# A change to a kernel

A Trainium2 kernel in raw Bass. Each change is traced through the code before it is run; then its result is given, and at the end why.

## The inputs

From the reference program:

~~~python
D_MODEL = 1024
BATCH = 1
SEQ = 512
DEPTH = 1
CHUNK = 64
N_META = 16
PAD = CHUNK - N_META
A_KDIM = 128
A_HEADS = D_MODEL // A_KDIM
A_FDIM = A_HEADS * A_KDIM
A_WIDTH = D_MODEL // 2
A_VDIM = A_WIDTH // A_HEADS
POOL_WINDOWS = (2, 4, 8, 16)
B_GROUPS = 4
B_WIDTH = D_MODEL // 2
B_GDIM = B_WIDTH // B_GROUPS
N_BRANCH = 2
SPLITS = (A_FDIM, 2 * A_FDIM, 2 * A_FDIM + A_WIDTH, 2 * A_FDIM + 2 * A_WIDTH,
          2 * A_FDIM + 2 * A_WIDTH + B_WIDTH, 2 * A_FDIM + 2 * A_WIDTH + B_WIDTH + D_MODEL)
IN_COLS = 2 * A_FDIM + 2 * A_WIDTH + B_WIDTH + N_BRANCH * D_MODEL
D_FF = ((8 * D_MODEL // 3 + 127) // 128) * 128
CONV_W = 3
EPS = 1e-6
BLOCK_Q = 128
RMS_EPS = 1e-6
MLA_HEADS = 16
MLA_Q_RANK = 256
MLA_KV_RANK = 128
MLA_NOPE_DIM = 64
MLA_ROPE_DIM = 32
MLA_V_DIM = 64
MLA_WIDTH = MLA_HEADS * MLA_V_DIM
MLA_SCALE = 1.0 / math.sqrt(MLA_NOPE_DIM + MLA_ROPE_DIM)
ROPE_THETA = 10000.0
FOX_HEADS = 16
FOX_HEAD_DIM = 64
FOX_WIDTH = FOX_HEADS * FOX_HEAD_DIM
def setup_inputs(seed=0):
    out = dict(first_inputs(seed))
    for name, value in second_inputs(seed + 1).items():
        if name != "x":
            out[name + "_2"] = value
    return out
def setup_inputs(seed=0):
    import zlib
    import numpy as np
    out = dict(_drawn_inputs(seed))
    spreads = {}
    factors = {'b_f': 8.0, 'conv_b': 7.901}
    for name, (base, spread) in spreads.items():
        noise = np.random.default_rng([zlib.crc32(name.encode()), seed]).standard_normal(out[name].shape)
        drawn = base * np.exp(spread * noise) if base else spread * noise
        out[name] = __import__('jax').numpy.asarray(drawn.astype(out[name].dtype))
    for name, factor in factors.items():
        out[name] = (out[name] * factor).astype(out[name].dtype)
    return out
~~~

## The kernel

This version passes the check below. Parts that the changes do not touch are left out, as marked.

~~~python
from contextlib import ExitStack
import numpy as np
import concourse.bass as bass
from concourse import mybir
F32 = mybir.dt.float32
F32R = mybir.dt.float32r
BF16 = mybir.dt.bfloat16
U8 = mybir.dt.uint8
ALU = mybir.AluOpType
ACT = mybir.ActivationFunctionType
AX = mybir.AxisListType
P = 128
D = 1024
KT = D // P
NM = 16
SEQ = 512
# ... lines 17 to 20 left out
D_FF = 2816
FT = D_FF // P
POOL_WINDOWS = (2, 4, 8, 16)
PADC = 16
# ... lines 25 to 30 stand in the diff
QW = NOPE + ROPE
DV = 64
QB = SEQ // P
# ... lines 34 to 74 left out
        self.unit, self.col, self.kt, self.x, self.k0 = unit, col, kt, x, k0
        self.mode, self.slot, self.first, self.last, self.name = mode, slot, first, last, name
class Plan:
    def __init__(self):
        self.units = []
        self.pieces = []
        self.tile = {}
        self.unit_end = []
# ... lines 83 to 98 stand in the diff
            self.tile[name] = [slot, 0, self.uses[slot]]
            self.uses[slot] += 1
# ... lines 101 to 106 stand in the diff
    def two(names, w, col0, x, kt=KT, mode="full"):
# ... lines 108 to 123 left out
    for j in range(2):
# ... lines 125 to 133 stand in the diff
            pl.piece(("pool", g), pl.pool_unit, 128 * g, 1, "pd", slot=(n + 1) % 2, k0=g)
# ... lines 135 to 153 left out
        for i, (k0, kt) in enumerate(((0, 8), (8, 8), (16, 6))):
# ... lines 155 to 163 left out
    for i, name in enumerate((("ckv", 0), ("kpe", 0))):
# ... lines 165 to 173 stand in the diff
    for hd in range(HEADS):
        pl.piece(("mq", hd), pl.uq[hd // 8], 128 * (hd % 8), 2, "cq", "real", slot=0)
# ... lines 176 to 184 left out
    order = [("xq", 0), ("xk", 0)]
    for x in range(1, KT):
        order += [("xq", x), ("xk", x)]
    for kind, x in order:
# ... lines 189 to 204 left out
def build_program(nc: bass.Bass, a, out):
    pl = make_plan()
    NU = len(pl.units)
    ctx = ExitStack()
    with ctx:
        def at(name, shape, dt, offset):
            size = int(np.prod(shape[1:])) * {F32: 4, F32R: 4, BF16: 2, U8: 1}[dt]
            return nc.alloc_sbuf_tensor_at(name, shape, dt, offset=offset), offset + size
        def sem(name):
# ... lines 214 to 228 stand in the diff
        pair1, o = at("pair1", [P, P], F32, o)
# ... lines 230 to 235 left out
        A = (o + 31) // 32 * 32
        B = A + KT * T * 4
        C = B + 2 * KT * T * 4
        hT, _ = at("hT", [P, KT, T], F32, A)
        mix, _ = at("mix", [P, KT, T], F32, A)
        omla, _ = at("omla", [P, KT, SEQ], F32, A)
        zhi, e = at("zhi", [P, KT, T], F32R, B)
        zlo, _ = at("zlo", [P, KT, T], F32R, e)
# ... lines 244 to 260 left out
        AVOFF = e
# ... lines 262 to 265 left out
        og, e = at("og", [P, 4, T], F32, e)
        pin, e = at("pin", [P, 4, T + PADC], F32, e)
# ... lines 268 to 276 left out
        pp = [at(f"pp{i}", [P, T + PADC], F32, GOFF + i * (T + PADC) * 4)[0] for i in range(2)]
# ... lines 278 to 284 stand in the diff
        ga2, _ = at("ga2", [P, 4, T], F32, C)
        ga = lambda k: pin[:, k, 0:T] if k < 4 else ga2[:, k - 4, :]
        oahi, e2 = at("oahi", [P, 4, T], F32R, C + 10240)
        oalo, e2 = at("oalo", [P, 4, T], F32R, e2)
        hT2, _ = at("hT2", [P, KT, T], F32, AVOFF)
# ... lines 290 to 314 left out
        r1, _ = at("r1", [P, SEQ], F32, N0)
        r1l, _ = at("r1l", [P, SEQ], F32, C + 2 * FT * SEQ * 4)
        r2t, _ = at("r2t", [P, SEQ], F32, C + (2 * FT + 1) * SEQ * 4)
        htok, e = at("htok", [P, QB, D], F32, C)
        vtok, e = at("vtok", [P, 5, D], F32, e)
        YOFF = e
# ... lines 321 to 335 left out
        fgt, _ = at("fgt", [64, 2, T], F32, N0)
# ... lines 337 to 347 left out
        e2 = YOFF + 2 * (1344 + 14 * P) * 4
        fq = [at(f"fq{i}", [P, SEQ], F32, e2 + i * SEQ * 4)[0] for i in range(2)]
        fk, e2 = at("fk", [P, T], F32, e2 + 2 * SEQ * 4)
        assert e2 <= MIXOFF
        mtok, _ = at("mtok", [P, QB, D], F32, C + 16384)
        fjunk, _ = at("fjunk", [P, 4, QB, 256], F32, YOFF)
        gpost, _ = at("gpost", [P, D], F32, C + 32768)
# ... lines 355 to 358 left out
        fsum, g12 = small[:, 96:112], small[:, 112:120]
# ... lines 360 to 367 stand in the diff
# ... lines 368 to 382 left out
        spilled, h_back = sem("spilled"), sem("h_back")
        mix_ready, mix2_ready = sem("mix_ready"), sem("mix2_ready")
        mixhi_ready, mixz_ready = sem("mixhi_ready"), sem("mixz_ready")
# ... lines 386 to 422 left out
        mla, fox = Attn("mla_"), Attn("fox_")
# ... lines 424 to 440 left out
        order = [(("v", j), []) for j in range(4)] + [(n, []) for n in (("q", 0), ("q", 1), ("f", 0), ("f", 1))]
        qf_tiles = [[("q", 2 * p), ("q", 2 * p + 1), ("f", 2 * p), ("f", 2 * p + 1)] for p in range(4)]
        beside = (qf_tiles[1] + [("pin", g) for g in range(4)], qf_tiles[2] + [("og", g) for g in range(4)],
                  qf_tiles[3] + [("g", 0, k) for k in range(4)],
                  [("g", 0, k) for k in range(4, 8)] + [("g", 1, k) for k in range(4)])
        for p, tiles in enumerate(beside):
            for i, n in enumerate(tiles):
# ... lines 448 to 452 left out
                order.append((n, steps))
# ... lines 454 to 459 stand in the diff
# ... lines 460 to 479 left out
        def _(sp):
            sp.dma_start(xm[:, :], a["meta_tokens"]).then_inc(x_in, 16)
            for cols in (slice(0, D // 2), slice(D // 2, D)):
# ... lines 483 to 497 stand in the diff
                        dst = raw[s][:, :].rearrange("p (k h c) -> p k h c", k=2, h=8)
                        hs = slice(part[1], part[1] + 8)
                        for k in range(2):
# ... lines 501 to 507 stand in the diff
                        src = a["w_pool"][0].rearrange("g c d -> c g d")
                        dst = raw[s][:, 0:512].rearrange("p (g d) -> p g d", g=4)
                    else:
# ... lines 511 to 517 stand in the diff
            trig_at = next(p.unit for p in pl.pieces if p.name == ("dn", 6)) + 2
            gpost_at = next(p.unit for p in pl.pieces if p.name == ("hy", 1, 6))
# ... lines 520 to 552 left out
                    sp.wait_ge(pe_mark, pl.tile[("dn", 7)][1])
# ... lines 554 to 559 left out
        def _(pool):
# ... lines 561 to 568 left out
# ... lines 569 to 591 stand in the diff
            X = {"z": (zhi, zlo), "ob": (obhi, oblo), "oa": (oahi, oalo), "g": (ghi, glo), "cq": (cqhi, cqlo),
                 "y": (yhi, ylo), "mx": (zhi, zlo)}
            at_piece = [0]
            def gemm_pair(names, x_wait):
                parts = [gemm_steps(name) for name in names]
# ... lines 597 to 599 left out
                for ins in ends:
                    ins.then_inc(pe_mark, 1)
            def gemm(name, x_wait=None):
                step = gemm_steps(name)
                p = pl.pieces[at_piece[0] - 1]
                for k in range(p.kt):
                    if x_wait is not None:
                        pe.wait_ge(x_wait, p.k0 + k + 1)
                    ins = step(k)
                ins.then_inc(pe_mark, 1)
            def gemm_steps(name):
                p = pl.pieces[at_piece[0]]
                assert p.name == name, (p.name, name)
# ... lines 613 to 624 stand in the diff
                        last = p.last and k == p.kt - 1 and w == 1
                        if p.mode == "values":
                            t0, _ = chunk(p.k0)
# ... lines 628 to 852 left out
            tile_freed(pe, ("dn", 6))
            tile_freed(pe, ("dn", 7))
# ... lines 855 to 926 left out
            def attention(A, project, between):
                for h in range(HEADS + 2):
                    project(h)
                    if h < HEADS:
                        scores(A, h, 0)
                        scores(A, h, 1)
                    if h >= 2:
                        weigh(A, h - 2)
                    between(h)
                    for i in range(4):
                        if 1 <= h <= HEADS:
                            turn(A, h - 1, i)
                        if h < HEADS and i < 2:
                            scores(A, h, i + 2)
# ... lines 941 to 973 left out
            def fox_project(h):
                if h == 0:
                    gemm(("xq", 0))
                    gemm(("xk", 0))
                    gemm(("xq", 1))
# ... lines 979 to 982 left out
            pe.wait_ge(acc_free[1], pl.tile[("xv", KT - 1)][2] + 1)
# ... lines 984 to 996 left out
        def _(act):
            steps, table = [0], [None]
            def A_(out_, in_, func, **kw):
                if func in (ACT.Silu, ACT.Sigmoid):
                    table[0] = func
                assert func not in (ACT.Exp, ACT.Ln) or table[0] == "log_exp"
                return nc.scalar.activation(out_, in_, func, **kw)
# ... lines 1004 to 1007 left out
            def tick(ins):
                steps[0] += 1
# ... lines 1010 to 1015 stand in the diff
# ... lines 1016 to 1028 left out
            def norm_hi(n, k):
                act.wait_ge(n.zt_ready, k + 1)
                A_(n.dst(k)[0], n.ztb[k % 2][:, :], ACT.Copy).then_inc(n.zhi_ready, 1)
            for k in range(KT):
                act.wait_ge(h_copied, k + 2)
                norm_sq(norm1, k)
# ... lines 1035 to 1043 stand in the diff
                    log_exp()
# ... lines 1045 to 1076 left out
            for name, hooks in order:
# ... lines 1078 to 1103 left out
                elif kind == "pool":
                    A_(halves(obhi[:, h, :]), src, ACT.Copy, scale=col("pscale", h)).then_inc(obhi_ready, 1)
# ... lines 1106 to 1112 left out
                else:
# ... lines 1114 to 1119 stand in the diff
            log_exp()
            for t in range(4):
# ... lines 1122 to 1127 left out
                act.wait_ge(on_ready, t + 1)
# ... lines 1129 to 1141 stand in the diff
            for k in range(KT):
                norm_hi(norm2, k)
            for j in range(FT // 2):
                for k in (2 * j, 2 * j + 1):
                    tile_done(act, ("u", k))
# ... lines 1147 to 1161 stand in the diff
                A_((qb[k % 2] if k else sumb)[:, :], hT[:, k, NM:T], ACT.Square, scale=col("final", k)).then_inc(fsq, 1)
# ... lines 1163 to 1194 left out
            for k in range(2):
                compressed(k, ("cq", k))
# ... lines 1197 to 1202 stand in the diff
            h_out(4, 5)
# ... lines 1204 to 1215 left out
            tick(A_(f1, f1, ACT.Exp, scale=-1.0))
# ... lines 1217 to 1222 stand in the diff
                    act.wait_ge(mla.s_done, 4 * (x - 1))
                tile_free(A_(halves(kh[x % 2][0:NOPE, :]), acc_full(("mk", x), slice(0, NOPE)), ACT.Copy), ("mk", x))
            def attention(A, project, ahead, after):
                log_exp()
                for h in range(HEADS + 2):
                    project(h)
                    for i in range(4):
                        if h < HEADS:
                            if h >= 2 and i == 0:
                                act.wait_ge(A.g_turned, 4 * (h - 1))
                            act.wait_ge(A.m_ready, 4 * h + i + 1)
                            s = 4 * (h % 2) + i
                            dst = Pm[h % 2][:, ATT_OFF[i]:ATT_OFF[i] + ATT_N[i]]
                            dst = halves(dst) if i == 3 else dst
                            A_(dst, s_view(i), ACT.Exp, bias=negmax[:, s:s + 1],
                               accum_out=rowsum[:, s:s + 1]).then_inc(A.p_exp, 1)
                        if i == 1:
                            ahead(h)
                        if h >= 2 and i == 1:
                            x, r = h - 2, 64 * (h % 2)
                            act.wait_ge(A.o_done, x + 1)
                            A_(omla[r:r + 64, x // 2, :], PS[r:r + 64, 7, :], ACT.Copy).then_inc(A.o_ready, 1)
                        if 1 <= h <= HEADS and i in (1, 3):
                            x, g = h - 1, i - 1
                            act.wait_ge(A.g_turned, 4 * x + g + 1)
                            if x >= 2:
                                act.wait_ge(A.o_done, x - 1)
                            rows, n = (NM, 512) if g == 0 else (P, 384)
                            A_(PT[x % 2][0:rows, G_COL[g]:G_COL[g] + n], PS[0:rows, 2, 0:n], ACT.Copy)\
                                .then_inc(A.pt_a, 1)
                        if i == 2:
                            after(h)
            def mla_project(h):
# ... lines 1256 to 1261 stand in the diff
            attention(mla, mla_project, lambda h: None, mla_after)
            def gated(kind, A, b):
                act.wait_ge(A.o_ready, HEADS)
                for k in range(KT):
                    tile_done(act, (kind, k))
                    if k >= 2:
                        act.wait_ge(ygt, KT * b + k - 1)
# ... lines 1269 to 1274 stand in the diff
                    if k >= 2:
# ... lines 1276 to 1281 stand in the diff
                tile_done(act, ("xv", k))
# ... lines 1283 to 1288 stand in the diff
                    act.wait_ge(fox_lo, 3 * (2 * x - 2))
                tile_free(A_(fq[x % 2][:, :], acc_real(("xq", x)), ACT.Copy, scale=FOX_SCALE), ("xq", x))
            def fk_out(x):
                tile_done(act, ("xk", x))
                if x:
                    act.wait_ge(fox_lo, 3 * 2 * x)
                tile_free(A_(halves(fk[:, :]), acc_full(("xk", x)), ACT.Copy), ("xk", x))
            def split_hi(h):
# ... lines 1297 to 1300 left out
                tile_freed(act, ("xq", h // 2))
                tile_freed(act, ("xk", h // 2))
                q = fq[h // 2 % 2]
                A_(xqa[i][r, :], q[r, :], ACT.Copy).then_inc(fox_hi, 1)
                A_(xka[i][r, :], fk[r, :], ACT.Copy).then_inc(fox_hi, 1)
                A_(xqb[i][r, :], q[r, :], ACT.Copy).then_inc(fox_hi, 1)
                A_(xka[i][o, :], fk[r, :], ACT.Copy).then_inc(fox_hi, 1)
            def fox_project(h):
                if h == 0:
                    act.wait_ge(xv_turned, KT)
# ... lines 1311 to 1317 stand in the diff
            def fox_after(h):
# ... lines 1319 to 1324 left out
            tile_done(act, ("hg", 1, 7))
            for k in range(KT):
                act.wait_ge(mix2_ready, k + 1)
                A_(zhi[:, k, 0:SEQ], mix2[:, k, :], ACT.Copy).then_inc(fmixhi, 1)
            log_exp()
            for j in range(4):
                for i in range(QB):
                    n = ("fin", j, i)
# ... lines 1333 to 1338 stand in the diff
                        tick(A_(v, v, ACT.Ln, scale=1.0 / D, bias=epst))
# ... lines 1340 to 1342 left out
        def _(dve):
            V = nc.vector
            steps = [0]
            def tick(ins):
                steps[0] += 1
# ... lines 1348 to 1353 stand in the diff
                    if k > 1:
# ... lines 1355 to 1395 left out
            def norm_zt(n, k):
                if k == 0:
                    dve.wait_ge(n.rb_ready, 1)
                V.scalar_tensor_tensor(out=n.ztb[k % 2][:, :], in0=n.src(k), scalar=col(n.gain, k),
                                       in1=n.rbb[:, :], op0=ALU.mult, op1=ALU.mult).then_inc(n.zt_ready, 1)
            def norm_lo(n, k):
                dve.wait_ge(n.zhi_ready, k + 1)
                h_, l_ = n.dst(k)
                V.tensor_tensor(l_, n.ztb[k % 2][:, :], h_.bitcast(F32), ALU.subtract).then_inc(n.z_ready, 1)
            def norm_split(n):
                for k in range(n.K + 1):
                    if k < n.K:
                        if k >= 2:
                            dve.wait_ge(n.z_ready, k - 1)
# ... lines 1410 to 1416 stand in the diff
# ... lines 1417 to 1539 left out
                tile_freed(dve, ("pin", g))
# ... lines 1541 to 1568 left out
            for idx, (name, hooks) in enumerate(order):
# ... lines 1570 to 1577 left out
                if kind == "f":
# ... lines 1579 to 1584 left out
                    V.tensor_scalar(k_, f, -1.0, 1.0, ALU.mult, ALU.add).then_inc(f_ready, 1)
                    dve.wait_ge(ln_ready, h + 1)
                    V.tensor_tensor_scan(f, rmask[:, :], f, 0.0, ALU.mult, ALU.add).then_inc(a_ready, 1)
                if name == ("q", 5):
                    dve.wait_ge(spilled, 16)
# ... lines 1590 to 1592 left out
                elif kind == "og" and 1 <= h <= 2:
# ... lines 1594 to 1603 stand in the diff
                                            in1=E[1][:, t % 2, :], op0=ALU.mult, op1=ALU.mult))
                settle()
                V.tensor_tensor(oT[:, t, :], oT[:, t, :], og[:, t, :], ALU.mult).then_inc(on_ready, 1)
# ... lines 1607 to 1612 stand in the diff
                tile_freed(dve, ("g", 1, k))
                if k >= 2:
                    dve.wait_ge(mix_ready, k - 1)
# ... lines 1616 to 1629 stand in the diff
# ... lines 1630 to 1635 left out
            for j in range(FT // 2):
                for k in (2 * j, 2 * j + 1):
# ... lines 1638 to 1640 left out
                        tile_freed(dve, ("vv", k - 2))
                    tick(V.tensor_scalar(c, u[:, NM:T], col("convw", 2 * FT + k), col("convb", k), ALU.mult, ALU.add))
                    settle()
                    tick(V.scalar_tensor_tensor(out=c, in0=u[:, NM - 1:T - 1], scalar=col("convw", FT + k), in1=c,
                                                op0=ALU.mult, op1=ALU.add))
# ... lines 1646 to 1651 stand in the diff
# ... lines 1652 to 1655 left out
                for k in (2 * j, 2 * j + 1):
# ... lines 1657 to 1662 stand in the diff
                for x, (sq_, acc) in enumerate(((qa, suma), (qb, sumb))):
                    dve.wait_ge(fsq, 2 * k + x + 1)
                    if k > 1:
# ... lines 1666 to 1675 stand in the diff
# ... lines 1676 to 1701 left out
            for k in range(KT + 1):
                if k < KT:
# ... lines 1704 to 1707 left out
                    V.scalar_tensor_tensor(out=nzt[k % 2][:, NM:T], in0=hT[:, k, NM:T], scalar=g12[:, k:k + 1],
                                           in1=nrb[:, NM:T], op0=ALU.mult, op1=ALU.mult).then_inc(h1_z, 1)
                if k:
                    dve.wait_ge(h1_hi, k)
                    V.tensor_tensor(zlo[:, k - 1, NM:T], nzt[(k - 1) % 2][:, NM:T], zhi[:, k - 1, NM:T].bitcast(F32),
                                    ALU.subtract).then_inc(h1_lo, 1)
            dve.wait_ge(r1_ready, 1)
# ... lines 1715 to 1720 stand in the diff
# ... lines 1721 to 1735 left out
            for i in range(5):
                for j in range(2):
                    n = ("mv", i, j)
# ... lines 1739 to 1744 stand in the diff
                    for i in range(4):
                        if h < HEADS:
                            dve.wait_ge(A.s_done, 4 * h + i + 1)
                            s = 4 * (h % 2) + i
                            V.tensor_reduce(negmax[:, s:s + 1], s_view(i), AX.XY if i == 3 else AX.X, ALU.max,
                                            negate=True).then_inc(A.m_ready, 1)
                        if i == 1:
                            between(h)
                        if 1 <= h <= HEADS and i >= 2:
                            x, g = h - 1, 2 * i - 3
                            dve.wait_ge(A.g_turned, 4 * x + g + 1)
                            if x >= 2:
                                dve.wait_ge(A.o_done, x - 1)
                            n = 512 if g == 1 else 384
                            V.tensor_copy(PT[x % 2][:, G_COL[g]:G_COL[g] + n], PS[:, 3, 0:n]).then_inc(A.pt_v, 1)
                    if h < HEADS:
                        dve.wait_ge(A.p_exp, 4 * h + 4)
                        s = 4 * (h % 2)
                        tick(V.reciprocal(rinv, rowsum[:, s:s + 4]))
                        settle()
                        for i in range(4):
                            t = Pm[h % 2][:, ATT_OFF[i]:ATT_OFF[i] + ATT_N[i]]
                            ins = V.tensor_scalar(t, t, rinv[:, i:i + 1], None, ALU.mult)
                            if i < 3:
                                tick(ins)
                        ins.then_inc(A.p_ready, 1)
# ... lines 1771 to 1790 left out
# ... lines 1791 to 1796 stand in the diff
# ... lines 1797 to 1802 left out
            def gated(kind, A, b):
                dve.wait_ge(A.o_ready, HEADS)
                for k in range(KT):
# ... lines 1806 to 1808 left out
                    V.tensor_tensor(nzt[k % 2][:, 0:SEQ], omla[:, k, :], nsq[k % 2][:, 0:SEQ], ALU.mult).then_inc(ygt, 1)
# ... lines 1810 to 1817 stand in the diff
# ... lines 1818 to 1821 left out
                    if b:
# ... lines 1823 to 1832 stand in the diff
                tick(V.tensor_copy(xkb[i][o, :], nch[o, :].bitcast(F32)))
            settle()
            def split_lo(h):
                i, r = h % 2, slice(64 * (h % 2), 64 * (h % 2) + 64)
                o = slice(64 - r.start, 128 - r.start)
                dve.wait_ge(fox_hi, 4 * (h + 1))
                q = fq[h // 2 % 2]
# ... lines 1840 to 1846 stand in the diff
# ... lines 1847 to 1852 left out
            for j in range(4):
                cols = slice(256 * j, 256 * (j + 1))
                for i in range(QB):
                    n = ("fin", j, i)
                    dve.wait_ge(fin_sq, QB * j + i + 1)
# ... lines 1858 to 1863 stand in the diff
                        V.scalar_tensor_tensor(out=mtok[:, i, :], in0=mtok[:, i, :], scalar=ssum[:, i:i + 1],
                                               in1=htok[:, i, :], op0=ALU.mult, op1=ALU.add).then_inc(fin_out, 1)
# ... lines 1866 to 1881 left out
~~~

## The check

Each version is built for the chip and then run in the instruction-level simulator with its race detector on. The run must end, and the outputs must be finite and agree with the reference within bounds. A version can fail by a data race, a semaphore race, a deadlock, NaN or inf, wrong values, a read of memory that it has not written, or a refusal by the build. The simulator fills memory that was never written with NaN and refuses most reads of bytes that still belong to an earlier tile.

## Change 1, to the kernel above

~~~diff
--- before.py
+++ after.py
@@ -25,6 +25,7 @@
 CH = 128
 LEVELS = 7
 MASKC = 64 * (LEVELS + 1)
+RING = 3
 HEADS = 16
 ROPE = 32
 NOPE = 64
@@ -83,16 +84,19 @@
         self.uses = [0, 0]
         self.slot, self.before = [], []
         self.last, self.next_slot = {}, 0
+        self.turn = []
+        self.unit_of = {}
     def unit(self, parts, kt, cols, own_place=False):
         self.units.append((parts, kt, cols))
         self.unit_end.append(0)
-        self.before.append(self.last.get(self.next_slot))
-        self.slot.append(self.next_slot)
         if own_place:
-            self.before[-1] = None
+            self.before.append(None)
+            self.slot.append(RING)
         else:
+            self.before.append(self.last.get(self.next_slot))
+            self.slot.append(self.next_slot)
             self.last[self.next_slot] = len(self.units) - 1
-            self.next_slot = 1 - self.next_slot
+            self.next_slot = (self.next_slot + 1) % RING
         return len(self.units) - 1
     def piece(self, name, unit, col, kt, x, mode="full", slot=0, k0=0, first=True, last=True):
         if first:
@@ -101,6 +105,7 @@
         self.pieces.append(Piece(unit, col, kt, x, k0, mode, slot, first, last, name))
         self.tile[name][1] = len(self.pieces)
         self.unit_end[unit] = len(self.pieces)
+        self.unit_of.setdefault(name, []).append(unit)
 def make_plan():
     pl = Plan()
     n = 0
@@ -125,9 +130,10 @@
         pair("pin", B_IN, j)
     pair("q", A_Q, 2)
     pair("f", A_F, 2)
-    pl.pool_unit = pl.unit([("w_pool", 0, 0, 512, 0)], 1, 512, own_place=True)
     for j in range(2):
         u = pl.unit([("w_in", 0, A_OG + 256 * j, 256, 0)], KT, 256)
+        if j == 0:
+            pl.pool_unit = pl.unit([("w_pool", 0, 0, 512, 0)], 1, 512, own_place=True)
         for m in range(2):
             g = 2 * j + m
             pl.piece(("og", g), u, 128 * m, KT, "z", slot=n % 2)
@@ -165,9 +171,8 @@
         pl.piece(name, u, 128 * i, KT, "z", "full", slot=n % 2)
         n += 1
     pl.ukv = pl.unit([("w_ukv_2", 0, 0, 2048, 0)], 1, 2048)
-    pl.uq = [pl.unit([("w_uq", 0)], 2, 1024)]
-    pl.next_slot = 1 - pl.next_slot
-    pl.uq.append(pl.unit([("w_uq", 8)], 2, 1024))
+    pl.uq = [pl.unit([("w_uq", 8 * i)], 2, 1024) for i in range(2)]
+    pl.next_slot = pl.slot[pl.uq[0]]
     for i in range(5):
         for j in range(2):
             pl.piece(("mv", i, j), pl.ukv, j, 1, "ckv", "values", slot=j, k0=i)
@@ -214,15 +219,13 @@
             return ctx.enter_context(nc.semaphore(name))
         o = 16512
         raw, hi, lo = [], [], []
-        for i in range(2):
-            t, o = at(f"raw{i}", [P, 2048], F32, o)
+        for i in range(RING):
+            t, _ = at(f"raw{i}", [P, 2048], F32, o)
             raw.append(t)
-        for i in range(2):
+            t, o = at(f"wlo{i}", [P, 2048], F32R, o)
+            lo.append(t)
             t, o = at(f"whi{i}", [P, 2048], F32R, o)
             hi.append(t)
-        for i in range(2):
-            t, o = at(f"wlo{i}", [P, 2048], F32R, o)
-            lo.append(t)
         prm, o = at("prm", [P, 256], F32, o)
         ident, o = at("ident", [P, P], F32, o)
         ones, o = at("ones", [P, P], F32, o)
@@ -278,7 +281,11 @@
         P1_END = GOFF + 4 * T * 4 + 256
         assert P1_END <= nc.sbuf_usable_end, (P1_END, nc.sbuf_usable_end)
         wphi, e2 = at("wphi", [P, 512], F32R, A)
+        wpraw, _ = at("wpraw", [P, 512], F32, e2)
         wplo, e2 = at("wplo", [P, 512], F32R, e2)
+        raw.append(wpraw)
+        hi.append(wphi)
+        lo.append(wplo)
         pdhi = [at(f"pdhi{i}", [P, T], F32R, e2 + i * T * 4)[0] for i in range(2)]
         pdlo = [at(f"pdlo{i}", [P, T], F32R, e2 + (2 + i) * T * 4)[0] for i in range(2)]
         assert e2 + 4 * T * 4 <= B
@@ -360,8 +367,12 @@
         def col(name, k):
             r = ROWS[name][0]
             return prm[:, r + k:r + k + 1]
-        w_landed = [sem(f"w_landed{i}") for i in range(2)]
-        w_split = sem("w_split")
+        w_landed = [sem(f"w_landed{i}") for i in range(RING + 1)]
+        w_hi, w_lo = sem("w_hi"), sem("w_lo")
+        landed_at, n_landed = [], [0] * (RING + 1)
+        for parts, s_ in zip((x[0] for x in pl.units), pl.slot):
+            n_landed[s_] += 16 * sum(6 if x[0] == "w_uq" else 1 for x in parts)
+            landed_at.append(n_landed[s_])
         pe_mark = sem("pe_mark")
         acc_free = [sem(f"acc_free{i}") for i in range(2)]
         act_step, dve_step = sem("act_step"), sem("dve_step")
@@ -454,6 +465,23 @@
                 if n[0] == "og":
                     order.append((("pool", n[1]), []))
         order.append((("y", 0, 0), [(3, 9)]))
+        def U(name, i=0):
+            return pl.unit_of[name][i]
+        seq = [U(n) for n in (("v", 0), ("v", 2), ("q", 0), ("f", 0), ("q", 2), ("f", 2), ("pin", 0), ("pin", 2), ("q", 4),
+                              ("f", 4), ("og", 0), ("og", 2), ("q", 6), ("f", 6), ("g", 0, 0), ("g", 0, 2), ("g", 0, 4),
+                              ("g", 0, 6), ("g", 1, 0), ("g", 1, 2), ("y", 0, 0), ("y", 0, 2))]
+        by_unit = {}
+        for n, _ in order:
+            if n[0] != "pool":
+                by_unit.setdefault(U(n), []).append(n)
+        first_of, end_of = {}, {}
+        for u, ahead in zip(seq, seq[2:]):
+            more = (ahead, pl.pool_unit) if ahead == U(("og", 0)) else (ahead,)
+            first_of[by_unit[u][0]] = more
+            end_of[by_unit[u][-1]] = more
+        MZ_AT = {10: (U(("mz", 0)),), 16: (U(("mz", 2)),), 17: (U(("mz", 4)),)}
+        XU_AT = {1: (U(("xk", 2)),), 3: (U(("xq", 4)),), 5: (U(("xk", 4)),), 7: (U(("xq", 6)),), 9: (U(("xk", 6)),),
+                 11: (U(("xz", 0)),), 13: (U(("xz", 2)),), 15: (U(("xz", 4)),)}
         ROW_LOADS = (("norm1_g", 0, "norm1"), ("lb_logits", 0, "lb0"), ("b_f", 0, "bf"), ("head_norm_g", 0, "head"),
                      ("pool_scale", 0, "pscale"), ("norm2_g", 0, "norm2"), ("final_norm_g", 0, "final"),
                      ("pre_norm_g_2", 0, "pre"), ("mla_q_norm_g_2", 0, "qn"), ("mla_kv_norm_g_2", 0, "kvn"),
@@ -483,15 +511,16 @@
                 for i in range(QB):
                     sp.dma_start(xt[:, i, cols], a["x"][0, P * i:P * (i + 1), cols])\
                       .then_inc(x_in if cols.start == 0 else x2_in, 16)
-            landed = [0, 0]
             def dram(name):
                 t = a[name]
                 return t if len(t.shape) == 2 else t.rearrange("l k n -> (l k) n")
             def load(u):
                 parts, kt, cols = pl.units[u]
-                s = u % 2
-                if u >= 2:
-                    sp.wait_ge(w_split, 2 * (u - 1))
+                s = pl.slot[u]
+                if pl.before[u] is not None:
+                    sp.wait_ge(pe_mark, pl.unit_end[pl.before[u]])
+                if u == pl.pool_unit:
+                    sp.wait_ge(spilled, 16)
                 for part in parts:
                     if part[0] == "w_uq":
                         src = a["w_uq_2"][0].rearrange("(k p) (h c) -> p k h c", p=P, c=QW)
@@ -501,7 +530,6 @@
                             for d0, s0, n in ((0, 0, QW), (96, NOPE + 16, 16), (112, NOPE, 16)):
                                 sp.dma_start(dst[:, k, :, d0:d0 + n], src[:, k, hs, s0:s0 + n])\
                                   .then_inc(w_landed[s], 16)
-                                landed[s] += 16
                         continue
                     name, row0, col0, n, d0 = part
                     if name == "w_pool":
@@ -511,7 +539,6 @@
                         src = dram(name)[row0:row0 + kt * P, col0:col0 + n].rearrange("(k p) c -> p k c", p=P)
                         dst = raw[s][:, 0:kt * cols].rearrange("p (k c) -> p k c", k=kt)[:, :, d0:d0 + n]
                     sp.dma_start(dst, src).then_inc(w_landed[s], 16)
-                    landed[s] += 16
             spill_at = 3
             back_at = next(p.unit for p in pl.pieces if p.name == ("y", 1, 0))
             meta_at = next(p.unit for p in pl.pieces if p.name == ("dn", 0)) + 1
@@ -569,23 +596,6 @@
             pool.wait_ge(const_ready, 5)
             nc.gpsimd.memset(pair1[64:P, 64:P], 1.0).then_inc(const_ready, 1)
             pool.wait_ge(const_ready, 6)
-            landed = [0, 0]
-            for u in range(NU):
-                parts, kt, cols = pl.units[u]
-                s, n = u % 2, kt * cols
-                landed[s] += 16 * sum(6 if p[0] == "w_uq" else 1 for p in parts)
-                pool.wait_ge(w_landed[s], landed[s])
-                if pl.before[u] is not None:
-                    pool.wait_ge(pe_mark, pl.unit_end[pl.before[u]])
-                hi_, lo_ = hi[pl.slot[u]], lo[pl.slot[u]]
-                if u == pl.pool_unit:
-                    pool.wait_ge(spilled, 16)
-                    hi_, lo_ = wphi, wplo
-                nc.gpsimd.tensor_scalar(hi_[:, 0:n], raw[s][:, 0:n], 1.0, 1.0, ALU.mult, ALU.mult)\
-                  .then_inc(w_split, 1)
-                pool.wait_ge(w_split, 2 * u + 1)
-                nc.gpsimd.tensor_tensor(lo_[:, 0:n], raw[s][:, 0:n], hi_[:, 0:n].bitcast(F32), ALU.subtract)\
-                  .then_inc(w_split, 1)
         @block.tensor
         def _(pe):
             mm, tr = nc.tensor.matmul, nc.tensor.transpose
@@ -613,12 +623,12 @@
                 at_piece[0] += 1
                 parts, kt, cols = pl.units[p.unit]
                 s = pl.slot[p.unit]
-                pe.wait_ge(w_split, 2 * p.unit + 2)
+                pe.wait_ge(w_lo, p.unit + 1)
                 slot, _, uses = pl.tile[name]
                 if p.first and uses:
                     pe.wait_ge(acc_free[slot], uses)
                 W = [t[:, 0:kt * cols].rearrange("p (k c) -> p k c", k=kt)
-                     for t in ((wphi, wplo) if p.x == "pd" else (hi[s], lo[s]))]
+                     for t in (hi[s], lo[s])]
                 def step(k):
                     for w, x in ((0, 0), (0, 1), (1, 0)):
                         first = p.first and k == 0 and w == 0 and x == 0
@@ -1010,6 +1020,12 @@
                 ins.then_inc(act_step, 1)
             def settle():
                 act.wait_ge(act_step, steps[0])
+            def w_high(*units):
+                for u in units:
+                    _, kt, cols = pl.units[u]
+                    s_ = pl.slot[u]
+                    act.wait_ge(w_landed[s_], landed_at[u])
+                    A_(hi[s_][:, 0:kt * cols], raw[s_][:, 0:kt * cols], ACT.Copy).then_inc(w_hi, 1)
             def norm_sq(n, k):
                 dst = n.sqb[k % 2]
                 if n.summed:
@@ -1035,9 +1051,11 @@
             log_exp()
             act.wait_ge(lb_sub, 1)
             A_(lbe, lbt, ACT.Exp).then_inc(lb_exp, 1)
+            w_high(0)
             norm_rb(norm1)
             for k in range(KT):
                 norm_hi(norm1, k)
+            w_high(1)
             def rec_step(p, i):
                 b = 9 * p
                 def level_exp(x):
@@ -1114,6 +1132,8 @@
                     tile_free(A_(halves(pin[:, h, PADC:]), src, ACT.Copy), name)
                 if hooks and hooks[-1][1] == 0:
                     rec_after(hooks[-1][0])
+                w_high(*first_of.get(name, ()))
+            w_high(U(("y", 0, 4)), U(("y", 0, 6)))
             act.wait_ge(o_copied, 20)
             for t in range(2):
                 A_(E[0][:, t, :], oT[:, t, :], ACT.Square).then_inc(osq, 1)
@@ -1129,13 +1149,19 @@
                 A_(oahi[:, t, :], oT[:, t, :], ACT.Copy).then_inc(oahi_ready, 1)
                 if t < 2:
                     A_(E[0][:, t, :], oT[:, t + 2, :], ACT.Square).then_inc(osq, 1)
+                w_high((U(("g", 1, 4)), U(("g", 1, 6)), U(("y", 1, 0)), U(("y", 1, 2)))[t])
             for k in range(4, KT):
                 tile_done(act, ("g", 1, k))
                 tile_free(A_(halves(ga(k)), acc_full(("g", 1, k)), ACT.Sigmoid), ("g", 1, k))
+            w_high(U(("y", 1, 4)), U(("y", 1, 6)))
             for k in range(KT):
                 act.wait_ge(mix_ready, k + 1)
                 A_(zhi[:, k, :], mix[:, k, :], ACT.Copy).then_inc(mixhi_ready, 1)
-            for k in range(KT):
+                if k in (4, 6):
+                    w_high(U(("out", k - 4)))
+            for k in range(KT):
+                if k % 2 == 0:
+                    w_high((U(("out", 4)), U(("out", 6)), U(("u", 0)), U(("vv", 0)))[k // 2])
                 tile_freed(act, ("out", k))
                 norm_sq(norm2, k)
             norm_rb(norm2)
@@ -1147,15 +1173,22 @@
                     if k >= 2:
                         act.wait_ge(c_ready, k - 1)
                     tile_free(A_(halves(ub[k % 2][:, :]), acc_full(("u", k)), ACT.Copy), ("u", k))
+                    if k % 2 == 0:
+                        w_high(U(("u", k + 2)) if k + 2 < FT else U(("dn", 0)))
                 for k in (2 * j, 2 * j + 1):
                     act.wait_ge(c_ready, k + 1)
                     A_(cb[k % 2][:, :], cb[k % 2][:, :], ACT.Silu).then_inc(silu_ready, 1)
+                w_high(U(("vv", 2 * j + 2)) if 2 * j + 2 < FT else U(("dn", 0), 1))
                 for k in (2 * j, 2 * j + 1):
                     tile_freed(act, ("vv", k))
                     A_(ghi[:, k, :], gt[k % 2][:, :], ACT.Copy).then_inc(ghi_ready, 1)
             log_exp()
             for k in range(KT):
+                if k % 2 == 0:
+                    w_high(U(("dn", k), 2), U(("dn", k + 2)) if k + 2 < KT else U(("cq", 0)))
                 tile_freed(act, ("dn", k))
+                if k % 2 == 1:
+                    w_high(U(("dn", k + 1), 1) if k + 1 < KT else U(("ckv", 0)))
                 if k >= 3:
                     act.wait_ge(fadd, 2 * (k - 2))
                 A_((qa[k % 2] if k else suma)[:, :], hT[:, k, NM:T], ACT.Square).then_inc(fsq, 1)
@@ -1197,6 +1230,7 @@
                 act.wait_ge(h1_ready, KT)
                 norm_sq(normq, k)
                 h_out(2 * k, 2 * k + 1)
+            w_high(pl.ukv)
             compressed(2, ("ckv", 0))
             norm_rb(normq)
             norm_sq(normk, 0)
@@ -1217,6 +1251,7 @@
             settle()
             A_(f1, f1, ACT.Ln, bias=ones[0:HEADS, 0:1]).then_inc(fl_abs, 1)
             h_out(6, 7)
+            w_high(*pl.uq)
             def k_out(x):
                 tile_done(act, ("mk", x))
                 if x >= 2:
@@ -1256,6 +1291,7 @@
                 if h == 0:
                     k_out(0)
                     k_out(1)
+                w_high(*MZ_AT.get(h, ()))
             def mla_after(h):
                 if 1 <= h < HEADS - 1:
                     k_out(h + 1)
@@ -1269,6 +1305,12 @@
                     tile_free(A_(nsq[k % 2][:, 0:SEQ], acc_real((kind, k)), ACT.Silu), (kind, k))
                     act.wait_ge(ygt, KT * b + k + 1)
                     A_(yhi[:, k, :], nzt[k % 2][:, 0:SEQ], ACT.Copy).then_inc(yhi_r, 1)
+                    if k == 2:
+                        w_high(U((kind, 6)))
+                    elif k == 4:
+                        w_high(U(("hg", b, 0)))
+                    elif k == 6:
+                        w_high(U(("hy", b, 0)))
             def gates(b):
                 act.wait_ge(y_ready, KT * (b + 1))
                 for k in range(KT):
@@ -1276,6 +1318,11 @@
                         tile_freed(act, ("hy", b, k - 2))
                     tile_done(act, ("hg", b, k))
                     tile_free(A_(nsq[k % 2][:, 0:SEQ], acc_real(("hg", b, k)), ACT.Sigmoid), ("hg", b, k))
+                    nxt = [U(("xv", 0)), U(("xv", 2))] if b == 0 else [U(("fin", 0, 0)), U(("fin", 1, 0))]
+                    if k % 2 == 0:
+                        w_high(U(("hg", b, k + 2)) if k + 2 < KT else nxt[0])
+                    else:
+                        w_high(U(("hy", b, k + 1)) if k + 1 < KT else nxt[1])
             gated("mz", mla, 0)
             gates(0)
             for k in range(KT):
@@ -1283,6 +1330,8 @@
                 if k >= 2:
                     act.wait_ge(xv_turned, k - 1)
                 tile_free(A_(halves(nzt[k % 2][:, :]), acc_full(("xv", k)), ACT.Copy), ("xv", k))
+                if k % 2 == 0:
+                    w_high((U(("xv", 4)), U(("xv", 6)), U(("xq", 0)), U(("xk", 0)))[k // 2])
             def fq_out(x):
                 tile_done(act, ("xq", x))
                 if x >= 2:
@@ -1311,7 +1360,9 @@
                     fq_out(0)
                     fk_out(0)
                     split_hi(0)
+                    w_high(U(("xq", 2)))
                     fq_out(1)
+                w_high(*XU_AT.get(h, ()))
             def fox_ahead(h):
                 if h < HEADS - 1:
                     split_hi(h + 1)
@@ -1333,6 +1384,8 @@
                     tile_done(act, n)
                     A_(fjunk[:, j, i, :], acc_real(n, n=256), ACT.Square, accum_out=fsum[:, 4 * i + j:4 * i + j + 1])\
                         .then_inc(fin_sq, 1)
+                    if i == 1 and j < 2:
+                        w_high(U(("fin", j + 2, 0)))
                     if j == 3:
                         v = ssum[:, i:i + 1]
                         act.wait_ge(fin_sum, i + 1)
@@ -1348,6 +1401,13 @@
                 ins.then_inc(dve_step, 1)
             def settle():
                 dve.wait_ge(dve_step, steps[0])
+            def w_low(*units):
+                for u in units:
+                    _, kt, cols = pl.units[u]
+                    s_, n_ = pl.slot[u], kt * cols
+                    dve.wait_ge(w_hi, u + 1)
+                    V.tensor_tensor(lo[s_][:, 0:n_], raw[s_][:, 0:n_], hi[s_][:, 0:n_].bitcast(F32), ALU.subtract)\
+                     .then_inc(w_lo, 1)
             def norm_add(n, k):
                 if k:
                     dve.wait_ge(n.sq_ready, k + 1)
@@ -1410,7 +1470,9 @@
                         norm_zt(n, k)
                     if k >= 1:
                         norm_lo(n, k - 1)
+            w_low(0)
             norm_split(norm1)
+            w_low(1)
             def values_out(j, turned, copied, dst):
                 dve.wait_ge(turned, j + 1)
                 V.tensor_copy(dst[0:NM, 0, P * j:P * (j + 1)], PS[0:NM, 5, 0:P]).then_inc(copied, 1)
@@ -1594,10 +1656,18 @@
                     pool_prep(h + 1)
                 elif kind == "pool":
                     pool_out(h)
+                w_low(*end_of.get(name, ()))
+            def mix_lo(k):
+                dve.wait_ge(mixhi_ready, k + 1)
+                dve.wait_ge(mix_ready, k + 1)
+                V.tensor_tensor(zlo[:, k, :], mix[:, k, :], zhi[:, k, :].bitcast(F32), ALU.subtract)\
+                 .then_inc(mixz_ready, 1)
             for t in range(4):
                 for k in (2 * t, 2 * t + 1):
                     if k:
                         branch_b(k)
+                if t == 0:
+                    w_low(U(("y", 0, 4)), U(("y", 0, 6)))
                 tile_freed(dve, ("og", t))
                 dve.wait_ge(orn, t + 1)
                 tick(V.scalar_tensor_tensor(out=oT[:, t, :], in0=oT[:, t, :], scalar=col("head", t),
@@ -1607,6 +1677,8 @@
                 dve.wait_ge(oahi_ready, t + 1)
                 V.tensor_tensor(oalo[:, t, :], oT[:, t, :], oahi[:, t, :].bitcast(F32), ALU.subtract)\
                  .then_inc(oa_ready, 1)
+                w_low((U(("g", 1, 4)), U(("g", 1, 6)), U(("y", 1, 0)), U(("y", 1, 2)))[t])
+            w_low(U(("y", 1, 4)), U(("y", 1, 6)))
             for k in range(KT):
                 n = ("y", 1, k)
                 tile_done(dve, n)
@@ -1616,14 +1688,16 @@
                 tile_free(V.tensor_tensor(halves(tmp[k % 2][:, :]), acc_full(n), halves(ga(k)), ALU.mult), n)
                 tile_freed(dve, n)
                 V.tensor_tensor(mix[:, k, :], mix[:, k, :], tmp[k % 2][:, :], ALU.add).then_inc(mix_ready, 1)
-            for k in range(KT):
-                dve.wait_ge(mixhi_ready, k + 1)
-                dve.wait_ge(mix_ready, k + 1)
-                V.tensor_tensor(zlo[:, k, :], mix[:, k, :], zhi[:, k, :].bitcast(F32), ALU.subtract)\
-                 .then_inc(mixz_ready, 1)
+                if k:
+                    mix_lo(k - 1)
+                if k in (5, 7):
+                    w_low(U(("out", k - 5)))
+            mix_lo(KT - 1)
             dve.wait_ge(h_back, 16)
             dve.wait_ge(mixz_ready, KT)
             for k in range(KT):
+                if k % 2 == 0:
+                    w_low((U(("out", 4)), U(("out", 6)), U(("u", 0)), U(("vv", 0)))[k // 2])
                 n = ("out", k)
                 tile_done(dve, n)
                 tile_free(V.tensor_tensor(halves(hT[:, k, :]), acc_full(n), halves(hT2[:, k, :]), ALU.add), n)
@@ -1646,6 +1720,7 @@
                     settle()
                     V.scalar_tensor_tensor(out=c, in0=u[:, NM - 2:T - 2], scalar=col("convw", k), in1=c,
                                            op0=ALU.mult, op1=ALU.add).then_inc(c_ready, 1)
+                w_low(U(("u", 2 * j + 2)) if 2 * j + 2 < FT else U(("dn", 0)))
                 for k in (2 * j, 2 * j + 1):
                     n = ("vv", k)
                     tile_done(dve, n)
@@ -1657,6 +1732,7 @@
                     dve.wait_ge(ghi_ready, k + 1)
                     V.tensor_tensor(glo[:, k, :], gt[k % 2][:, :], ghi[:, k, :].bitcast(F32), ALU.subtract)\
                      .then_inc(g_ready, 1)
+                w_low(U(("vv", 2 * j + 2)) if 2 * j + 2 < FT else U(("dn", 0), 1))
             tick(V.tensor_tensor(g12, prm[:, ROWS["final"][0]:ROWS["final"][0] + KT],
                                  prm[:, ROWS["pre"][0]:ROWS["pre"][0] + KT], ALU.mult))
             def sums_add(k):
@@ -1666,10 +1742,12 @@
                         dve.wait_ge(fadd, 2 * (k - 2) + x + 1)
                     V.tensor_tensor(acc[:, :], acc[:, :], sq_[k % 2][:, :], ALU.add).then_inc(fadd, 1)
             for j in range(4):
+                w_low(U(("dn", 2 * j), 2), U(("dn", 2 * j + 2)) if j < 3 else U(("cq", 0)))
                 for k in (2 * j, 2 * j + 1):
                     n = ("dn", k)
                     tile_done(dve, n)
                     tile_free(V.tensor_tensor(hT[:, k, NM:T], acc_real(n), hT[:, k, NM:T], ALU.add), n)
+                w_low(U(("dn", 2 * j + 2), 1) if j < 3 else U(("ckv", 0)))
                 for k in (2 * j, 2 * j + 1):
                     if k:
                         sums_add(k)
@@ -1715,6 +1793,7 @@
             for k in range(KT):
                 V.scalar_tensor_tensor(out=hT[:, k, NM:T], in0=hT[:, k, NM:T], scalar=col("final", k), in1=r1[:, :],
                                        op0=ALU.mult, op1=ALU.mult).then_inc(h1_ready, 1)
+            w_low(pl.ukv)
             norm_split(normq)
             dve.wait_ge(normq.z_ready, 2)
             norm_split(normk)
@@ -1739,6 +1818,8 @@
                     rows = NM if i == 0 else P
                     tile_done(dve, n)
                     tile_free(V.tensor_copy(vtok[0:rows, i, SEQ * j:SEQ * (j + 1)], acc_real(n, slice(0, rows))), n)
+                if i == 1:
+                    w_low(*pl.uq)
             def attention(A, project, between):
                 for h in range(HEADS + 2):
                     project(h)
@@ -1791,6 +1872,7 @@
             def mla_project(h):
                 if h >= 2:
                     gate_sums(h - 2)
+                w_low(*MZ_AT.get(h - 1, ()))
                 for x in ([0, 1] if h == 0 else [h + 1]):
                     if x < HEADS:
                         n = ("mq", x)
@@ -1810,8 +1892,17 @@
                     dve.wait_ge(yhi_r, KT * b + k + 1)
                     V.tensor_tensor(ylo[:, k, :], nzt[k % 2][:, 0:SEQ], yhi[:, k, :].bitcast(F32), ALU.subtract)\
                      .then_inc(y_ready, 1)
+                    if k == 3:
+                        w_low(U((kind, 6)))
+                    elif k == 5:
+                        w_low(U(("hg", b, 0)))
+                    elif k == 7:
+                        w_low(U(("hy", b, 0)))
             def gates(b):
+                nxt = [U(("xv", 0)), U(("xv", 2))] if b == 0 else [U(("fin", 0, 0)), U(("fin", 1, 0))]
                 for k in range(KT):
+                    if k % 2 == 0:
+                        w_low(U(("hg", b, k + 2)) if k + 2 < KT else nxt[0])
                     n = ("hy", b, k)
                     tile_done(dve, n)
                     tile_freed(dve, ("hg", b, k))
@@ -1823,10 +1914,14 @@
                         tile_freed(dve, n)
                         V.tensor_tensor(mix2[:, k, :], mix2[:, k, :], nzt[k % 2][:, 0:SEQ], ALU.add)\
                          .then_inc(mix2_ready, 1)
+                    if k % 2 == 1:
+                        w_low(U(("hy", b, k + 1)) if k + 1 < KT else nxt[1])
             gated("mz", mla, 0)
             gates(0)
             for k in range(KT):
                 values_out(k, xv_turned, xv_copied, vtok)
+                if k % 2 == 0:
+                    w_low((U(("xv", 4)), U(("xv", 6)), U(("xq", 0)), U(("xk", 0)))[k // 2])
             settle()
             for i in range(2):
                 o = slice(64 - 64 * i, P - 64 * i)
@@ -1840,7 +1935,12 @@
                 V.tensor_tensor(xqa[i][o, :], q[r, :], xqa[i][r, :].bitcast(F32), ALU.subtract).then_inc(fox_lo, 1)
                 V.tensor_tensor(xkb[i][r, :], fk[r, :], xka[i][r, :].bitcast(F32), ALU.subtract).then_inc(fox_lo, 1)
                 V.tensor_copy(xqb[i][o, :], pick[o, h:h + 1].bitcast(F32).broadcast_to([64, SEQ])).then_inc(fox_lo, 1)
-            attention(fox, lambda h: split_lo(0) if h == 0 else None, lambda h: split_lo(h + 1) if h < HEADS - 1 else None)
+            def fox_project(h):
+                if h == 0:
+                    split_lo(0)
+                    w_low(U(("xq", 2)))
+                w_low(*XU_AT.get(h - 1, ()))
+            attention(fox, fox_project, lambda h: split_lo(h + 1) if h < HEADS - 1 else None)
             gated("xz", fox, 1)
             dve.wait_ge(y_ready, 2 * KT)
             gates(1)
@@ -1858,6 +1958,8 @@
                     if j == 3:
                         V.tensor_reduce(ssum[:, i:i + 1], fsum[:, 4 * i:4 * i + 4], AX.X, ALU.add).then_inc(fin_sum, 1)
                     tile_free(V.tensor_tensor(mtok[:, i, cols], acc_real(n, n=256), gpost[:, cols], ALU.mult), n)
+                    if i == 3 and j < 2:
+                        w_low(U(("fin", j + 2, 0)))
                     if j == 3:
                         tile_freed(dve, n)
                         dve.wait_ge(fin_rstd, i + 1)
~~~

### Trace

1. The diff, in order.
- `RING = 3`. `Plan.unit` uses `RING` slots, gives the pool unit slot 3, and `unit_of` maps a name to its units.
- The pool unit moves between the two `og` units. After both `uq` units, `next_slot` returns to the slot of `uq[0]`.
- SBUF: `raw{i}` and `wlo{i}` share an offset, then comes `whi{i}`. `wpraw` and `wplo` share an offset in region A.
- Semaphores: `w_landed` x4, `w_hi` and `w_lo`; `w_split` goes. `landed_at` holds cumulative thresholds.
- Schedule tables: `seq`, `first_of`, `end_of`, `MZ_AT`, `XU_AT`.
- SP `load`: slot from `pl.slot`, waits on `pe_mark`, and on `spilled` for the pool unit.
- The Pool split loop is removed. PE waits `w_lo >= unit + 1` and reads `hi[s]`, `lo[s]`.
- ACT: `w_high` plus its many calls. DVE: `w_low` plus its calls; `mix_lo` moves into the y loop; a `fox_project` appears.

2. Space. Before: six 8192-byte tensors, 49152 bytes. After: `t, _ = at(f"raw{i}"...)` does not advance `o`, so each slot takes 8192 for raw/lo plus 8192 for hi. Three slots give 49152 bytes, and every later offset is unchanged.

3. Is the raw/lo alias safe? `w_low` waits `w_hi >= u + 1`, posted by the ACT copy that reads raw, then writes `lo` from `raw` over identical addresses with one element per position. The next DMA into those bytes waits `pe_mark >= unit_end[before[u]]`. ACT reaches `hi[s]` only after `w_landed`, hence after that same wait. Closed by the `pe_mark` wait.

4. Are the completion counts sound? The Trainium skill's DMA page warns that two DMAs in flight on one semaphore can fill each other's count. Here a slot's next load is issued only after PE consumed the previous unit, which had fully landed. Inside a unit the threshold is the total (6 x 16 for `w_uq`). It holds.

5. Pool unit. The first units are v0, v2, q0, f0, q2, f2, pin0, pin2, q4, f4, og0 = 0..10, pool = 11, og2 = 12. `first_of[("q", 4)]` is (og0, pool), so `w_hi` runs in unit order. `wpraw` is loaded after `spilled`. `hi[3]` is `wphi` and `lo[3]` is `wplo`. In order.

6. Operands. ACT Copy from F32 to F32R in SBUF is the form `norm_hi` already has. The DVE subtract reads two SBUF inputs, both from partition 0. No PSUM or quadrant trouble.

7. Middle schedule, y to out. ACT calls y04, y06; then g14, g16, y10, y12 over t; then y14, y16, out0, out2, out4, out6, u0, vv0. DVE makes the same sequence. For example y16 needs the y10/y11 unit finished on PE, and the acc slots that PE needs there are already freed by ACT's g1 copies. The SP events near `back_at` are in left-out lines and are not guessed at. `mix_lo(k - 1)` writes `zlo` during y1, after the last `g` piece, which is the last reader of z.

8. FFN and dn. At k = 0 ACT does (dn0 third, dn2 first), at k = 1 dn2 second. DVE at j = 0 does the same pair, then dn2 second. At j = 3 the conditional covers only the second argument, giving dn6 third and cq0, then ckv0. ACT agrees at k = 6 and 7. The `fadd` waits at k = 6 need 8, and DVE has posted 10 by the end of j = 2. Nothing circular.

9. Now the MLA heads. `MZ_AT = {10: mz0, 16: mz2, 17: mz4}`. ACT: `for h in range(HEADS + 2)` with `w_high(*MZ_AT.get(h, ()))`, h = 0..17, so keys 10, 16 and 17 are all met. DVE: the same range, but `w_low(*MZ_AT.get(h - 1, ()))`. h - 1 runs from -1 to 16: key 10 at h = 11, key 16 at h = 17. Key 17 would need h = 18, which does not occur.

10. Is mz4 lowered elsewhere? `w_low` is a new name, so every call is in the diff. After the attention, `gated` calls only `U((kind, 6))`, hg and hy. No call covers mz4. Call mz0 unit m: mz2 = m+1, mz4 = m+2, mz6 = m+3, hg0 = m+4, hy0 = m+5. After h = 17, `w_lo` is m+2.

11. First consequence. PE needs `w_lo >= m+3` for mz4. DVE handles tiles mz0..mz3 and at k = 3 runs `w_low(mz6)`; its `w_hi >= m+4` comes from ACT at k = 2. `w_lo` becomes m+3, so PE goes ahead on mz4 with `lo[s]` still holding the raw weights. The product is then about (hi + raw), near double: finite and wrong. The bytes are ordered through w_landed, ACT, `w_hi`, DVE and `w_lo`, so no race.

12. From there the count stays one short: PE may start unit u only after DVE has lowered u+1. Does this stop somewhere? k = 5: hg0, count m+4, which frees mz6. k = 7: hy0, m+5, which frees hg0. gates k = 0: hg2 is lowered before tile hy0, m+6, which frees hy0. k = 1: hy2, m+7, which frees hg2. The same works through k = 6 (xv0, m+13, counting xv0 as unit m+12) and k = 7.

13. Step 12's k = 6 figure is off by one: lowering xv0 = m+12 posts the value m+12, enough for hy6 = m+11. k = 7 lowers xv2 and posts m+13, freeing xv0. In the xv loop k = 0, 2, 4, 6 lower xv4, xv6, xq0, xk0, each after a tile whose unit is already free. Final count m+17, with xq0 = m+16 and xk0 = m+17.

14. Fox start. PE: `gemm(("xq", 0))` needs m+17, met. `gemm(("xk", 0))` needs m+18. The next DVE post is `w_low(U(("xq", 2)))`, but `fox_project(0)` first runs `split_lo(0)`, which does `dve.wait_ge(fox_hi, 4 * (h + 1))`, that is 4. ACT posts `fox_hi` in `split_hi(0)`, after `fk_out(0)` with `tile_done(act, ("xk", 0))`. That needs PE's xk0. PE waits for DVE, DVE for ACT, ACT for PE. The cycle is closed on every schedule.

15. The rest briefly. `XU_AT` keys reach 15, so DVE's h - 1 meets all of them. The `fin` calls match on both engines.

16. Weighing. The missing `w_low` for mz4 corrupts an intermediate first, but outputs are compared only if the run ends. The count left one short makes PE, ACT and DVE wait on one another at the first fox head, on every schedule. Left-out SP or PE lines could only bring an earlier stop. The forecast is a hang, with wrong values behind it.

Verdict before the run: it deadlocks (chance of passing: 3 in 100).

### Result

The version read memory that it had not written, or went out of bounds.

~~~text
RuntimeError: Attempt to read data for sbuf tensor wlo1_53 (id: 10) accessed memory that's potentially conflicting with
  - raw1_52 (line 217, 
~~~

## Trying a fix

Steps 9 to 11 found the missing `w_low` for mz4. That unit is likely in slot 1, so PE's read of `wlo1` (id 10) meets bytes still owned by `raw1`: a refusal before step 14's hang. The message is cut after "line 217, ".

~~~diff
--- before.py
+++ after.py
@@ -1917,4 +1917,5 @@
                     if k % 2 == 1:
                         w_low(U(("hy", b, k + 1)) if k + 1 < KT else nxt[1])
+            w_low(U(("mz", 4)))
             gated("mz", mla, 0)
             gates(0)
~~~

DVE now lowers mz4 after mz2 and before mz6, the order in which ACT posts `w_hi`. ACT posts mz4 at h = 17 without waiting for this call, so no cycle arises. The `w_lo` count is again exact through xk0, which also removes the later hang. `XU_AT` ends at 15 and needs no mend. The Fox, second gate and final phases have not yet run; left-out PE and SP lines there remain the risk. Chance of passing: 85 in 100.

The patched version passed the check.

The run confirms that lowering `mz` 4 clears the refusal and that the count then carries the later phases to the end; the patched version was not run on a chip. Counted from the printed schedule, `mz` 0, 2 and 4 take slots 2, 0 and 1, so the slot that the try called likely is the one that the message names. The patch cures the fault and gives up no part of the change: DVE's one missing subtract now stands between attention and `gated`. Moving key 17 of `MZ_AT` to 16, beside `mz` 2, would be another place, untried here.

## Why change 1 failed

The deciding rule is the check's own: the simulator refuses most reads of bytes that still belong to an earlier tile. `w_lo` only counts, so the value that PE awaits for `mz` 4 came from another unit's subtract, and it said nothing about who owned those bytes.

Before the change, Pool's `for u in range(NU)` lowered every unit in turn, and the raw and low parts had separate bytes.

By the code a chip would multiply with raw weights as the low part, then hang at the first fox head (not run).

The trace in hindsight. Step 16 ranked the cause of steps 9 to 11 wrongly: its "The forecast is a hang, with wrong values behind it" and the verdict drawn from it are false for this check. It weighed the unlowered slot only as a wrong value, although `raw{i}` and `wlo{i}` are separate tensors at one offset. Step 11's "`lo[s]` still holding the raw weights" is the refused read, and PE comes to it well before the fox heads.

Step 3 closed the alias as safe on the `pe_mark` wait, before showing that every unit gets a `w_low`; step 10 contradicted it and did not reopen it. Step 12's figure for `xv` 0 was wrong and step 13 corrected it.

The recount upholds step 14: after lowering `xk` 0 the count is m+17, and PE needs m+18.

To carry over. When split work moves into per-engine schedules keyed by loop index, check that every unit is still handled on each engine, and that a shifted lookup such as `h - 1` reaches every key. Where the skipped write aliases another tensor, rank the refused read ahead of later hangs.
